# A change to a kernel

A Trainium2 kernel in raw Bass. Each change is traced through the code before it is run; then its result is given, and at the end why.

## The inputs

From the reference program:

~~~python
D_MODEL = 2048
BATCH = 1
SEQ = 256
DEPTH = 1
D_CONV = D_MODEL // 2
CONV_GROUPS = 16
CONV_WIDTH = 3
D_ATTN = D_MODEL - D_CONV
N_HEADS = 8
HEAD_DIM = D_ATTN // N_HEADS
D_MIX = D_CONV + D_ATTN
D_IN = 4 * D_CONV + 4 * D_ATTN
MOBA_BLOCK = 256
MOBA_TOPK = 3
Q_CHUNK = 64
EPS = 1e-6
CONV_WIDTH_2 = D_MODEL // 2
CONV_KERNEL = 31
SSM_WIDTH = D_MODEL // 2
SSM_GROUP = 16
SSM_GROUPS = SSM_WIDTH // SSM_GROUP
SSM_STATE = 64
N_BRANCHES = 2
IN_WIDTH = 2 * CONV_WIDTH_2 + SSM_WIDTH + N_BRANCHES * D_MODEL
PEER_HEADS = 8
PEER_KEYS = 128
PEER_EXPERTS = PEER_KEYS * PEER_KEYS
PEER_QDIM = 256
PEER_HALF = PEER_QDIM // 2
PEER_TOPK = 16
PEER_TOKEN_BLOCK = 128
RMS_EPS = 1e-6
LN_EPS = 1e-5
DT_MIN = 1e-3
DT_MAX = 1e-1
_drawn_inputs = setup_inputs
def setup_inputs(seed=0):
    out = dict(first_inputs(seed))
    for name, value in second_inputs(seed + 1).items():
        if name != "x":
            out[name + "_2"] = value
    return out
def setup_inputs(seed=0):
    import zlib
    import numpy as np
    out = dict(_drawn_inputs(seed))
    spreads = {}
    factors = {'norm_mix_2': 3.772,
     'b_gate_2': 26.162,
     'conv_b_dw_2': 13.373,
     'conv_ln_g_2': 13.105,
     'conv_ln_b_2': 24.348,
     'ssm_a_re_2': 64.0,
     'ssm_a_im_2': 19.653,
     'ssm_log_dt_2': 20.602,
     'ssm_b_re_2': 31.662,
     'ssm_b_im_2': 31.44,
     'ssm_c_re_2': 32.6,
     'ssm_c_im_2': 30.749,
     'norm_final_2': 20.167,
     'norm_ffn_2': 13.841}
    for name, (base, spread) in spreads.items():
        noise = np.random.default_rng([zlib.crc32(name.encode()), seed]).standard_normal(out[name].shape)
        drawn = base * np.exp(spread * noise) if base else spread * noise
        out[name] = __import__('jax').numpy.asarray(drawn.astype(out[name].dtype))
    for name, factor in factors.items():
        out[name] = (out[name] * factor).astype(out[name].dtype)
    return out
~~~

## The kernel

This version passes the check below. Parts that the changes do not touch are left out, as marked.

~~~python
from contextlib import ExitStack, contextmanager
import concourse.bass as bass
import concourse.mybir as mybir
F32 = mybir.dt.float32
F32R = mybir.dt.float32r
I32 = mybir.dt.int32
U32 = mybir.dt.uint32
ALU = mybir.AluOpType
ACT = mybir.ActivationFunctionType
AX_X = mybir.AxisListType.X
P = 128
T = 256
TT = T // P
D = 2048
KD = D // P
HALF = D // 2
KH = HALF // P
HEADS = 8
HEAD_DIM = P
# ... lines 20 to 27 left out
PEER_H, PEER_K, KEYS = 8, 16, 128
HEAD_PARTS = ((0, 1), (1, 4), (4, 8))
# ... lines 30 to 43 left out
ROW = [row_of(s) for s in range(4 * PICKS)]
# ... lines 45 to 47 left out
SLAB = 2048
NSLAB = 4
NHIGH = 2
PSLOTS = 2
SQ = 4
TILE_IN = 0
TILE_OUT = TILE_IN + 64
TILE_IN2 = TILE_OUT + 16
TILE_GATE = TILE_IN2 + 24
TILE_CV = TILE_IN2 + 56
TILE_VG = TILE_CV + 16
TILE_OUT2 = TILE_VG + 32
TILE_WQ = TILE_OUT2 + 16
TILES = TILE_WQ + 16
# ... lines 62 to 77 stand in the diff
    return SPLIT_SLABS[i]
Q0, K0, V0, ZA0, HC0, CG0, BG0, ZC0 = range(0, 64, 8)
GLU0, SIG0, SSM0, GA0, CONV0, LNSQ0 = 0, 8, 16, 24, 8, 56
def gb(n):
    return 40 + n if n < KH else n - KH
def val(u):
    return (8, 12, 48, 52)[u % 4]
BRANCH = [("glu", 0), ("sig", 0), ("glu", 1), ("sig", 1), *(("ssm", n) for n in range(4)),
          *((kind, n) for n in range(2, 8) for kind in ("glu", "sig")), *(("ssm", n) for n in range(4, 8))]
BRANCH_SLAB = {"glu": 0, "sig": KH, "ssm": 2 * KH}
BRANCH_SLOT = {"glu": GLU0, "sig": SIG0, "ssm": SSM0}
SUBT0 = 16
TOPK0 = 48
C_NORM, C_MIX, C_FFN, C_COUT, C_AOUT, C_CONV, C_QG, C_KG = 0, 16, 32, 48, 56, 64, 88, 89
C_GATE, C_CB, C_LNG, C_LNB, C_SKIP = 128, 160, 168, 176, 184
# ... lines 93 to 99 left out
class Chain:
    def __init__(self, eng, sem):
        self.eng, self.sem, self.n, self.base = eng, sem, 0, 0
    def step(self, ins):
        ins.then_inc(self.sem, 1)
        self.n += 1
    def wait(self, but=0):
        self.eng.wait_ge(self.sem, self.base + (self.n - but))
# ... lines 108 to 112 left out
        before = self.n
# ... lines 114 to 118 left out
def build(nc, d):
    ctx = ExitStack()
    with ctx:
        def sb(name, shape, dt=F32):
            return ctx.enter_context(nc.sbuf_tensor(name, shape, dt))
        def sem(name):
            return ctx.enter_context(nc.semaphore(name))
        with nc.sbuf_tensor("weight_low", [P, NSLAB, SLAB], F32R) as w_low, \
                nc.sbuf_tensor("operand_parts", [P, 2, KD, T], F32R) as o_parts, \
                nc.sbuf_tensor("weight_high", [P, NHIGH, SLAB], F32R) as w_high:
            pass
        w_raw = sb("weight_raw", [P, NSLAB, SLAB])
        opnd = sb("operand", [P, 2, KD, T])
        rows_high = sb("rows_high", [P, NHIGH, SLAB])
# ... lines 133 to 141 left out
        norm_ws, params = scan_ws[:, 0:2048], scan_ws[:, 3072:3584]
# ... lines 143 to 149 left out
        normed_in = slots[:, 24:40, :]
# ... lines 151 to 154 left out
        def slot(s, n=1):
            if isinstance(s, int):
                return slots_f[:, s * T:(s + n) * T]
            return slots_f[:, bass.ds(s * T, n * T)]
# ... lines 159 to 195 left out
        rows = [rows_high[:, n, :] for n in range(2)] + [rows_a[:, n * D:(n + 1) * D] for n in range(2)] \
            + [slots_f[:, n * D:(n + 1) * D] for n in range(3, 6)] + [w_raw[:, n, :] for n in range(MORE_ROWS)]
        ps_p = ps[:, 0:PSLOTS, 0:T]
        ps_w = ps[:, 0:PSLOTS, :].rearrange("p a (c t) -> p a c t", c=2)
        ps_m = ps[:, 2:4, :]
        ps_n, ps_s, ps_pt, ps_o = ps[:, 4, :], ps[:, 5, 0:384], ps[:, 6, 0:384], ps[:, 7, 0:T]
        ps_v = ps[:, 0:4, :]
        ps_bu = [ps[:, bank, :] for bank in (4, 5, 6, 7)]
        x_in = [sem(f"x_in{g}") for g in range(4)]
        raw_landed = [sem(f"raw_landed{b}") for b in range(NSLAB)]
        params_in, ssm_in, b_in, c_in, subk_in, gain_in = (sem(n) for n in ("params_in", "ssm_in", "b_in", "c_in", "subk_in", "gain_in"))
        consts_ready, mask_ready, c_signed = sem("consts_ready"), sem("mask_ready"), sem("c_signed")
        consts_set, mask_set = sem("consts_set"), sem("mask_set")
# ... lines 209 to 215 stand in the diff
        squared, sq_summed, acc_summed = sem("squared"), sem("sq_summed"), sem("acc_summed")
        rooted, rstd_ready, h_scaled = sem("rooted"), sem("rstd_ready"), sem("h_scaled")
        dve_step = sem("dve_step")
        bdiag_ready, powers_ready = sem("bdiag_ready"), sem("powers_ready")
        head_squared, head_summed, qk_ready, v_copied, v_turned, v_ready = (
            sem(n) for n in ("head_squared", "head_summed", "qk_ready", "v_copied", "v_turned", "v_ready"))
        scores_done, nmax_ready, exp_ready, probs_ready, probs_turned, pt_ready, out_done, out_ready = (
            sem(n) for n in ("scores_done", "nmax_ready", "exp_ready", "probs_ready", "probs_turned", "pt_ready",
                             "out_done", "out_ready"))
        half_read, zc_silu = sem("half_read"), sem("zc_silu")
        za_silu, yconv_raw, y_final = sem("za_silu"), sem("yconv_raw"), sem("y_final")
        scanned, z_ready, conv_done, centred, ln_scaled, conv_act = (
            sem(n) for n in ("scanned", "z_ready", "conv_done", "centred", "ln_scaled", "conv_act"))
        val_gated, merged = sem("val_gated"), sem("merged")
        picks_ready, best_ready, best_exp, dots_ready, gelu_ready, w_ready, diag_ready = (
            sem(n) for n in ("picks_ready", "best_ready", "best_exp", "dots_ready", "gelu_ready", "w_ready", "diag_ready"))
        zero_ready = sem("zero_ready")
        gathered = [sem(f"gathered{n}") for n in range(ROWS)]
        row_free = [sem(f"row_free{n}") for n in range(ROWS)]
        v_summed, v_read, y_ready, out_squared, out_rooted, normed, stored = (
            sem(n) for n in ("v_summed", "v_read", "y_ready", "out_squared", "out_rooted", "normed", "stored"))
# ... lines 237 to 249 left out
        def _(sp):
            for g in range(4):
                sp.dma_start(x_t[:, 4 * g:4 * g + 4, :], d["x"][:, 4 * g:4 * g + 4, :]).then_inc(x_in[g], 16)
            w_in, w_out, w_in2, w_val, w_gate, w_cv, w_out2, w_q = (d[n] for n in (
                "w_in", "w_out", "w_in_2", "ssm_w_val_2", "ssm_w_gate_2", "conv_w_out_2", "w_out_2", "peer_w_q_2"))
            def load(w, slab, last_tile):
                at = len(slab_ends)
                if at >= NSLAB:
                    sp.wait_ge(proj_done, slab_ends[at - NSLAB])
                sp.dma_start(w_raw[:, at % NSLAB, :], w[slab]).then_inc(raw_landed[at % NSLAB], 16)
                slab_ends.append(last_tile)
            slab_ends = []
            for t in range(32):
                if t == NSLAB:
                    sp.dma_start(b_nat, d["ssm_b"]).then_inc(b_in, 16)
                load(w_in, 4 * KH + t, TILE_IN + t + 1)
            for part in (0, 2, 1, 3):
                for t in range(KH):
                    load(w_in, part * KH + t, TILE_IN + len(slab_ends) + 1)
# ... lines 269 to 273 left out
            for t, (kind, n) in enumerate(BRANCH):
                load(w_in2, BRANCH_SLAB[kind] + n, TILE_IN2 + t + 1)
            for t in range(32):
                load(w_in2, 3 * KH + t, TILE_GATE + t + 1)
            for j in range(8):
                load(w_cv, j, TILE_CV + 2 * j + 2)
            for u in range(8):
                for m, w in enumerate((w_val, w_gate)):
# ... lines 282 to 296 left out
                    sp.dma_start(d["out"][0, t * P:(t + 1) * P, cols], y_tok[:, t, cols]).then_inc(stored, 16)
            sp.wait_ge(stored, 16 * 2 * TT)
        @block.gpsimd
        def _(pool):
            nc.gpsimd.memset(ident[:, :], 0.0).then_inc(consts_set, 1)
            nc.gpsimd.memset(ones[:, :], 1.0).then_inc(consts_ready, 1)
            pool.wait_ge(consts_set, 1)
            nc.gpsimd.affine_select(out=ident[:, :], in_=ident[:, :], compare_op=ALU.not_equal, fill=1.0, base=0,
                                    pattern=[[-1, P]], channel_multiplier=1).then_inc(consts_ready, 1)
            nc.gpsimd.memset(mask, 0.0).then_inc(mask_set, 1)
            pool.wait_ge(mask_set, 1)
            for lo in (0, 2 * P):
# ... lines 309 to 314 stand in the diff
            nc.gpsimd.memset(zero_row, 0.0).then_inc(zero_ready, 1)
            def gather(s, col, table):
                b = ROW[s]
                if USES[s] > 0:
                    pool.wait_ge(row_free[b], USES[s])
                nc.gpsimd.indirect_dma_start(
                    rows[b], None, table, bass.IndirectOffsetOnAxis(ap=picks[:, col:col + 1], axis=0),
                ).then_inc(gathered[b], 16)
            for t in range(TT):
                for v, table in ((0, d["peer_u_2"][0]), (1, d["peer_v_2"][0])):
                    parts = [(*heads, n + 1) for n, heads in enumerate(HEAD_PARTS)] if t == v == 0 \
                        else [(0, PEER_H, len(HEAD_PARTS) + t)]
                    for first, last, ready in parts:
                        pool.wait_ge(picks_ready, ready)
                        for i in range(first * PEER_K, last * PEER_K):
                            s = (2 * t + v) * PICKS + i
                            if UNPACED <= s < EARLY_PICKS:
                                slab = SLAB_WQ + slab_before(s)
                                pool.wait_ge(raw_landed[slab % NSLAB], 16 * (slab // NSLAB + 1))
                            if s == EARLY_PICKS:
                                pool.wait_ge(proj_done, TILES)
                            gather(s, t * PICKS + i, table)
        @block.tensor
        def _(pe):
            slabs = []
            def tile(tile0, t, operand, order=None, ready=None):
                kts = operand.shape[1]
                per = SLAB // kts // P
                n = t % per
                if n == 0:
                    pe.wait_ge(raw_landed[len(slabs) % NSLAB], 16 * (len(slabs) // NSLAB + 1))
                    slabs.append(tile0 + t)
                w = w_raw[:, (len(slabs) - 1) % NSLAB, :].rearrange("p (k n) -> p k n", k=kts)[:, :, n * P:(n + 1) * P]
                pe.wait_ge(proj_freed, tile0 + t + 1)
                order = list(range(kts)) if order is None else order
                for k in order:
                    if ready is not None:
                        pe.wait_ge(*ready(k))
                    mm = nc.tensor.matmul(ps_p[:, t % PSLOTS, :], w[:, k, :], operand[:, k, :], start=(k == order[0]),
                                          stop=(k == order[-1]))
                mm.then_inc(proj_done, 1)
            def split_product(i, sub=0, kts=KD, order=None, ready=None, place=lambda k: k):
                per = SLAB // kts // P
                t = split_tile(i) - (per - 1) + sub
# ... lines 359 to 366 stand in the diff
                pe.wait_ge(proj_freed, t + 1)
                for k in order:
                    if ready is not None:
# ... lines 370 to 376 stand in the diff
            def wide_product(i, order=None, ready=None, place=lambda k: k):
                t = split_tile(i)
                slabs.append(t)
                high = w_high[:, i % NHIGH, :].rearrange("p (k n) -> p k n", k=KD)
                low = w_low[:, split_slab(i) % NSLAB, :].rearrange("p (k n) -> p k n", k=KD)
                out = ps_w[:, t % PSLOTS]
                order = list(range(KD)) if order is None else order
                pe.wait_ge(w_high_ready, i + 1)
                pe.wait_ge(proj_freed, t + 1)
                for k in order:
# ... lines 387 to 393 stand in the diff
            def keep_clock(n):
                for _ in range(n):
                    nc.tensor.matmul(ps_s[:, 0:P], ones[:, :], ident[:, :], start=True, stop=True)
            def misc_bank(m, first):
                pe.wait_ge(misc_freed, m if first else m - 1)
                return ps_m[:, m % 2, :]
            def sum_square(n, count, q0, r):
                if n == 0 and r > 1:
                    pe.wait_ge(rooted, r - 1)
                pe.wait_ge(squared, q0 + n + 1)
                nc.tensor.matmul(ps_n[:, 0:T], ones[:, :], sq[:, n % SQ, :], start=(n == 0),
# ... lines 405 to 414 left out
            for n in [*range(0, 8, 2), *range(8, KD)]:
                if n < 8:
                    pe.wait_ge(x_paired, n // 2 + 1)
                elif n < 12:
# ... lines 419 to 424 left out
            for t in range(24):
                if t < PLAIN:
                    tile(TILE_IN, t, normed_in, ready=(lambda k: (h_scaled, k + 1)) if t == 0 else None)
                else:
                    wide_product(split_in(t), ready=(lambda k: k + 1) if t == PLAIN else None)
# ... lines 430 to 455 left out
            for t in range(8):
                wide_product(split_in(56 + t))
                for n in range(4):
                    if t < 2:
                        sum_square(4 * t + n, KH, 16, 10)
                    elif t in (4, 5):
                        sum_square(4 * (t - 4) + n, KH, 24, 11)
            for t in range(16):
                if t == 0:
                    pe.wait_ge(proj_freed, freed(TILE_OUT))
                wide_product(SPLIT_OUT + t, order=[*range(KH, KD), *range(KH)],
                              ready=(lambda k: KD + (k - KH if k >= KH else k + KH) + 1) if t == 0 else None)
# ... lines 468 to 478 left out
            pe.wait_ge(proj_freed, freed(TILE_IN2))
            def ssm_inputs(a):
                pe.wait_ge(proj_freed, freed(TILE_IN2 + BRANCH.index(("ssm", a)) + 1))
# ... lines 482 to 492 left out
                pe.wait_ge(c_signed, 1)
                for n in range(4):
                    a = 4 * half + n
                    pe.wait_ge(skip_ready, a + 1)
                    nc.tensor.matmul(ps_bu[n][:, 0:T].rearrange("p (j k) -> p j k", j=CHUNK), skip_diag[:, n, :],
                                     slot(SSM0 + a).rearrange("p (k j) -> p j k", j=CHUNK), start=True, stop=False, skip_group_check=True)
                    for c in range(2):
                        for j in range(4):
                            mm = nc.tensor.matmul(ps_bu[n][32 * j:32 * j + 32, 0:T].rearrange("p (j k) -> p j k", j=CHUNK), ct[:, c, a, 32 * j:32 * j + 32],
                                                  xs[:, :, c, 4 * n + j, :], start=False, stop=(c == 1), skip_group_check=True)
                    mm.then_inc(cy_done, 1)
# ... lines 504 to 513 stand in the diff
                split_product(SPLIT_GATE + t)
                if t == SSM_OUT:
                    pe.wait_ge(bu_freed, 16)
                    ssm_outputs(0)
                elif SSM_IN <= t < SSM_IN + 4:
                    ssm_inputs(t - SSM_IN + 4)
                elif t == LN_MEAN:
                    pe.wait_ge(conv_done, 1)
                    pe.wait_ge(rooted, 12)
                    pe.wait_ge(bu_freed, 32)
                    for n in range(KH):
                        mm = nc.tensor.matmul(ps_n[:, 0:T], ones[:, :], slot(CONV0 + n), start=(n == 0), stop=(n == KH - 1))
                    mm.then_inc(centred, 1)
                elif t == LN_VAR:
# ... lines 528 to 532 left out
            for t in range(16):
                tile(TILE_CV, t, slots[:, CONV0:CONV0 + KH, :], ready=(lambda k: (conv_act, k + 1)) if t == 0 else None)
# ... lines 535 to 537 left out
            for i in range(16):
                for m in range(2):
                    split_product(SPLIT_VG + i, m, KH, ready=(lambda k: O_Z + k + 1) if i == m == 0 else None)
            pe.wait_ge(proj_freed, freed(TILE_OUT2))
            for t in range(16):
                wide_product(SPLIT_OUT2 + t, ready=(lambda k: O_OUT2 + k + 1) if t == 0 else None, place=lambda k: (k + KH) % KD)
# ... lines 544 to 563 left out
            for n in range(16):
                tile(TILE_WQ, n, op_b, ready=(lambda k: (h_scaled, 2 * KD + k + 1)) if n == 0 else None)
# ... lines 566 to 587 left out
                                          skip_group_check=True)
                mm.then_inc(v_summed, 1)
        @block.scalar
        def _(act):
            def act_copy(dst, src):
                return nc.scalar.activation(dst, src, ACT.Copy)
            act.dma_start(params, d["params"]).then_inc(params_in, 16)
            act.dma_start(ssm_raw, d["ssm_rates"]).then_inc(ssm_in, 16)
            act.wait_ge(eps_ready, 2)
            def split_high(i):
                s = split_slab(i)
                act.wait_ge(raw_landed[s % NSLAB], 16 * (s // NSLAB + 1))
# ... lines 600 to 605 stand in the diff
                nc.scalar.activation(sq[:, n % SQ, :], src, ACT.Square).then_inc(squared, 1)
            def root(r, q_end, width, eps=eps_c, summed=sq_summed):
                act.wait_ge(summed, q_end)
                if r > 1:
                    act.wait_ge(rstd_ready, r - 1)
                nc.scalar.activation(sdev[:, 0:T], ps_n[:, 0:T], ACT.Sqrt, bias=eps, scale=1.0 / width).then_inc(rooted, 1)
            def half_out(t):
                act.wait_ge(proj_done, TILE_IN + t + 1)
                act_copy(slot(t), ps_w[:, t % PSLOTS, 0, :]).then_inc(half_read, 1)
            def read_out(tile0, n, dst, func=ACT.Copy, **kw):
                act.wait_ge(proj_done, tile0 + (n + 1))
                return nc.scalar.activation(dst, ps_p[:, n % PSLOTS, :], func, **kw).then_inc(proj_freed, 1)
# ... lines 618 to 626 left out
            split_high(split_in(PLAIN))
            for k in range(KD):
                act.wait_ge(h_scaled, k + 1)
                act_copy(o_high[:, k, :], normed_in[:, k, :]).then_inc(o_high_ready, 1)
            split_high(split_in(PLAIN + 1))
            for t in range(24):
                if t >= PLAIN:
                    half_out(t)
                    split_high(split_in(t + 2))
            act.wait_ge(proj_freed, freed(24))
            def head_inputs(head):
# ... lines 638 to 640 left out
                act_copy(att_v, slot(head + V0)).then_inc(v_copied, 1)
            def one_head(head):
                act.wait_ge(head_summed, head + 1)
                act.wait_ge(rstd_ready, head + 1)
                nc.scalar.activation(sdev, ps_n, ACT.Sqrt, bias=eps_c, scale=1.0 / HEAD_DIM).then_inc(rooted, 1)
                t = 24 + 4 * head
                half_out(t)
                split_high(split_in(t + 2))
                half_out(t + 1)
                split_high(split_in(t + 3))
                for j, (lo, hi) in enumerate(((0, P), (P, 3 * P))):
                    act.wait_ge(nmax_ready, head + 1)
                    nc.scalar.activation(att_p[:, lo:hi], att_s[:, lo:hi], ACT.Exp, bias=att_nmax[:, j:j + 1],
                                         scale=HEAD_DIM ** -0.5, accum_out=att_sum[:, j:j + 1]).then_inc(exp_ready, 1)
                half_out(t + 2)
                split_high(split_in(t + 4))
                act.wait_ge(probs_turned, head + 1)
                act_copy(att_pt, ps_pt).then_inc(pt_ready, 1)
# ... lines 659 to 661 left out
                split_high(split_in(t + 5))
                act.wait_ge(proj_freed, freed(24))
                act.wait_ge(out_done, head + 1)
                act_copy(slot(head + Q0), ps_o).then_inc(out_ready, 1)
# ... lines 666 to 673 left out
            for t in range(8):
                if t == 4:
                    act.wait_ge(yconv_raw, 1)
                for n in range(4):
                    if t < 2:
                        square(4 * t + n, 16, slot(Q0 + 4 * t + n))
                    elif t in (4, 5):
# ... lines 681 to 684 left out
                split_high(split_in(56 + t + 2))
# ... lines 686 to 689 left out
                elif t == 2:
                    nc.scalar.activation(slot(ZA0, KH), slot(ZA0, KH), ACT.Silu).then_inc(za_silu, 1)
                elif t == 5:
# ... lines 693 to 695 left out
            for k in range(KD):
                if k == 0:
                    act.wait_ge(proj_done, TILE_OUT)
                    act.wait_ge(y_final, 1)
                elif k >= KH:
                    act.wait_ge(y_final, k - KH + 2)
                src, dst = (Q0 + k, KH + k) if k < KH else (HC0 + k - KH, k - KH)
                act_copy(o_high[:, dst, :], slot(src)).then_inc(o_high_ready, 1)
                if k == 2:
                    conv_gate(7)
                elif k == KH + 3:
                    split_high(SPLIT_OUT + 1)
            def out_squares(tile0, split0, q0, beside=None):
                for n in range(KD):
                    if n == KD - 1:
                        nc.scalar.activation(small[:, 52:53], eps_c, ACT.Sqrt)
                    if n < KD - 2:
                        split_high(split0 + n + 2)
                    act.wait_ge(proj_freed, freed(tile0 + n + 1))
# ... lines 715 to 717 left out
            def ssm_matrices(n):
                if 4 <= n < 8:
                    u = n - 4
                    act.wait_ge(misc_done, M_B + u + 1)
                    act_copy(bt[:, u // 2, 4 * (u % 2):4 * (u % 2) + 4, :].rearrange("p a b -> p (a b)"),
                             ps_m[:, u % 2, :]).then_inc(misc_freed, 1)
                elif n == 12:
                    act.wait_ge(c_in, 16)
                    c_im = ct[:, 1].rearrange("p a b -> p (a b)")
                    nc.scalar.activation(c_im, c_im, ACT.Copy, scale=-1.0).then_inc(c_signed, 1)
            out_squares(TILE_OUT, SPLIT_OUT, 32, ssm_matrices)
            root(12, 1, D, summed=acc_summed)
            for k in range(KD):
                act.wait_ge(h_scaled, KD + k + 1)
                act_copy(o_high[:, k, :], normed_in[:, k, :]).then_inc(o_high_ready, 1)
            def ssm_inputs(a):
                act.wait_ge(bu_done, a + 1)
                for j in range(4):
                    act_copy(xs[:, :, :, (4 * a + j) % HPAIRS, :].rearrange("p j c k -> p c j k"),
                             ps_bu[j].rearrange("p (c k j) -> p c j k", c=2, k=CHUNKS)).then_inc(bu_freed, 1)
            def skip_matrix(a):
                nc.scalar.activation(skip_diag[:, a % 4, :], ident[:, :], ACT.Copy, scale=params[:, C_SKIP + a:C_SKIP + a + 1]).then_inc(skip_ready, 1)
            def ssm_gelu(a):
                act.wait_ge(cy_done, a + 1)
                nc.scalar.activation(slot(SSM0 + a).rearrange("p (k j) -> p k j", j=CHUNK),
                                     ps_bu[a % 4][:, 0:T].rearrange("p (j k) -> p k j", j=CHUNK),
                                     ACT.Gelu_apprx_tanh).then_inc(z_ready, 1)
            def z_high(a):
                act.wait_ge(z_ready, a + 1)
# ... lines 747 to 770 stand in the diff
                    for a in range(4):
                        ssm_gelu(a)
                elif t == LN_MEAN:
                    act.wait_ge(centred, 1)
                    nc.scalar.activation(sdev[:, 0:T], ps_n[:, 0:T], ACT.Copy, scale=1.0 / HALF).then_inc(rooted, 1)
                elif t == LN_SQUARE:
                    act.wait_ge(centred, 2)
                    for k in range(KH):
                        nc.scalar.activation(slot(LNSQ0 + k), slot(CONV0 + k), ACT.Square).then_inc(squared, 1)
                elif t == LN_VAR:
                    root(14, 56, HALF, ln_eps_c)
                elif t == LN_OUT:
                    for k in range(KH):
                        act.wait_ge(ln_scaled, k + 1)
                        nc.scalar.activation(slot(CONV0 + k), slot(CONV0 + k), ACT.Silu,
                                             bias=params[:, C_LNB + k:C_LNB + k + 1]).then_inc(conv_act, 1)
            for t in range(16):
                read_out(TILE_CV, t, conv_out(t).rearrange("p a t -> p (a t)"))
                if t < 4:
                    z_high(t)
                elif t < 8:
                    skip_matrix(t)
                elif t in (11, 13):
                    split_high(SPLIT_VG + (t - 11) // 2)
# ... lines 795 to 798 left out
            def merged_high(n):
                act.wait_ge(merged, n + 1)
                act_copy(o_high[:, (n + KH) % KD, :], slot(GA0 + n)).then_inc(o_high_ready, 1)
            for t in range(32):
# ... lines 803 to 805 left out
                read_out(TILE_VG, t, slot(val(u) + m), ACT.Copy if m < 2 else ACT.Sigmoid)
                if t % 2 == 1:
                    split_high(SPLIT_VG + t // 2 + 2)
# ... lines 809 to 811 left out
            act.wait_ge(proj_done, TILE_OUT2)
# ... lines 813 to 816 left out
            def scores_out(h):
                m = M_S[h]
                act.wait_ge(misc_done, m + 1)
                act_copy(x_f.rearrange("p (t a) -> p t a", t=TT)[:, :, 2 * h * KEYS:2 * (h + 1) * KEYS],
                         ps_m[:, m % 2, :].rearrange("p (t a) -> p t a", t=TT)).then_inc(misc_freed, 1)
            def tokens_out(u):
                act.wait_ge(misc_done, M_TOK[u] + 1)
                dst, t, g = (y_tok, h_tok)[u // 8], (u // 4) % 2, u % 4
                act_copy(dst[:, t, 512 * g:512 * g + 512], ps_m[:, M_TOK[u] % 2, :]).then_inc(misc_freed, 1)
            for u in range(8):
                tokens_out(u)
            for n in range(16):
                read_out(TILE_WQ, n, slot(n))
# ... lines 830 to 837 left out
            for t in range(TT):
# ... lines 839 to 841 left out
                for i in range(0, PICKS, 2):
# ... lines 843 to 845 left out
                    nc.scalar.activation(diag[:, i // 2 % 16, :], ident[:, :], ACT.Copy,
                                         scale=pick_w[:, t * P + i:t * P + i + 1]).then_inc(diag_ready, 1)
# ... lines 848 to 851 left out
                nc.scalar.activation(out_sd[:, t:t + 1], out_ss[:, t:t + 1], ACT.Sqrt, bias=eps_c, scale=1.0 / D).then_inc(out_rooted, 1)
# ... lines 853 to 855 left out
        def _(dve):
# ... lines 857 to 867 left out
            for n in range(4):
                v.tensor_tensor(x_sq[:, n, :], x_t[:, 12 + n, :], x_t[:, 12 + n, :], ALU.mult).then_inc(x_squared, 1)
            dve.wait_ge(params_in, 16)
            def sum_out(t):
                if t < PLAIN:
                    dve.wait_ge(proj_done, TILE_IN + t + 1)
                    v.tensor_copy(slot(t), ps_p[:, t % PSLOTS, :]).then_inc(proj_freed, 1)
                else:
                    dve.wait_ge(half_read, t - PLAIN + 1)
                    v.tensor_tensor(slot(t), slot(t), ps_w[:, t % PSLOTS, 1, :], ALU.add).then_inc(proj_freed, 1)
            def input_tile(t):
# ... lines 879 to 884 stand in the diff
            def invert_root(r):
                dve.wait_ge(rooted, r)
                v.reciprocal(rstd[:, 0:T], sdev[:, 0:T]).then_inc(rstd_ready, 1)
                dve.wait_ge(rstd_ready, r)
            def scale_residual(r, c0, operand):
                invert_root(r)
                for k in range(KD):
                    v.scalar_tensor_tensor(out=operand[:, k, :], in0=x_t[:, k, :], scalar=params[:, k + c0:k + c0 + 1],
                                           in1=rstd[:, 0:T], op0=ALU.mult, op1=ALU.mult).then_inc(h_scaled, 1)
            scale_residual(1, C_NORM, normed_in)
            for k in range(KD):
                dve.wait_ge(o_high_ready, k + 1)
                v.tensor_tensor(o_low[:, k, :], normed_in[:, k, :], o_high[:, k, :], ALU.subtract).then_inc(o_low_ready, 1)
# ... lines 898 to 995 left out
            while n < CHUNK:
# ... lines 997 to 999 left out
                for c, (p, q, op) in enumerate(((by_re, by_im, ALU.subtract), (by_im, by_re, ALU.add))):
# ... lines 1001 to 1012 left out
            for c, (p, q, op) in enumerate(((f_re, f_im, ALU.subtract), (f_im, f_re, ALU.add))):
# ... lines 1014 to 1023 left out
            def conv_tap(tap):
                lag = 2 - tap
                for n in range(KH):
                    w = params[:, C_CONV + tap * KH + n:C_CONV + tap * KH + n + 1]
# ... lines 1028 to 1036 left out
            for head in range(HEADS):
# ... lines 1038 to 1041 left out
                for c, (s0, gain) in enumerate(((Q0, C_QG), (K0, C_KG))):
                    v.scalar_tensor_tensor(out=att_qk[:, c * T:(c + 1) * T], in0=slot(head + s0),
                                           scalar=params[:, gain:gain + 1], in1=rstd[:, c * T:(c + 1) * T],
# ... lines 1045 to 1056 left out
                for j, (lo, hi) in enumerate(((0, P), (P, 3 * P))):
# ... lines 1058 to 1064 left out
                elif head == HEADS - 1:
# ... lines 1066 to 1073 left out
            def norm_branch(r, s0, c0, tile=None):
                invert_root(r)
                for n in range(KH):
                    if n == 4 and tile is not None:
                        sum_out(tile)
                    own.step(v.scalar_tensor_tensor(out=slot(s0 + n), in0=slot(s0 + n), scalar=params[:, c0 + n:c0 + n + 1],
# ... lines 1080 to 1087 left out
            split_low(split_in(63))
# ... lines 1089 to 1094 left out
            split_low(SPLIT_OUT)
# ... lines 1096 to 1098 left out
            for k in range(KD):
                src, dst = (Q0 + k, KH + k) if k < KH else (HC0 + k - KH, k - KH)
                dve.wait_ge(o_high_ready, KD + k + 1)
                v.tensor_tensor(o_low[:, dst, :], slot(src), o_high[:, dst, :], ALU.subtract).then_inc(o_low_ready, 1)
                if k == 4:
                    gated(7)
            split_low(SPLIT_OUT + 1)
            def add_residual(tile0, split0, q0):
                for n in range(KD + 2):
                    if n < KD:
                        dve.wait_ge(proj_done, tile0 + n + 1)
# ... lines 1110 to 1114 left out
                    elif n > 3:
# ... lines 1116 to 1118 left out
                    if n < KD - 2:
                        split_low(split0 + n + 2)
            add_residual(TILE_OUT, SPLIT_OUT, 32)
            scale_residual(12, C_MIX, normed_in)
            def operand_low(count, src, dst):
                dve.wait_ge(o_high_ready, count)
                v.tensor_tensor(o_low[:, dst, :], src, o_high[:, dst, :], ALU.subtract).then_inc(o_low_ready, 1)
            own.wait()
            dve.wait_ge(h_scaled, 2 * KD)
# ... lines 1128 to 1157 left out
            def conv(first, count, low, lags):
                for n in range(first, first + count):
                    dve.wait_ge(proj_freed, freed(TILE_IN2 + BRANCH.index(("sig", n)) + 1))
                    own.step(v.tensor_tensor(slot(GLU0 + n), slot(GLU0 + n), slot(SIG0 + n), ALU.mult))
                for lag in range(TAPS2):
                    for n in range(first, first + count):
                        own.wait(count - 1)
                        w = params[:, C_TAP + (TAPS2 - 1 - lag) * KH + n:C_TAP + (TAPS2 - 1 - lag) * KH + n + 1]
                        u, y = slot(GLU0 + n), slot(CONV0 + n)
                        if lag == 0:
                            own.step(v.tensor_scalar(y, u, w, params[:, C_CB + n:C_CB + n + 1], ALU.mult, ALU.add))
# ... lines 1169 to 1171 left out
                    if lag in lags:
                        split_low(SPLIT_GATE + low + lags.index(lag))
# ... lines 1174 to 1180 left out
            def scale_conv():
# ... lines 1182 to 1184 left out
                for n in range(KH):
                    v.scalar_tensor_tensor(out=slot(CONV0 + n), in0=slot(CONV0 + n), scalar=params[:, C_LNG + n:C_LNG + n + 1],
                                           in1=ln_rstd, op0=ALU.mult, op1=ALU.mult).then_inc(ln_scaled, 1)
            def gate_conv(u):
                dve.wait_ge(proj_freed, freed(TILE_CV + 2 * u + 2))
                own.step(v.tensor_tensor(slots[:, GA0 + 2 * u:GA0 + 2 * u + 2, :], slots[:, GA0 + 2 * u:GA0 + 2 * u + 2, :],
                                         conv_out(2 * u, 2), ALU.mult))
            def beside_scan(j):
                if j in LOW_STEPS:
                    split_low(SPLIT_GATE + 19 + LOW_STEPS.index(j))
                elif j == 5:
                    centre()
                elif j == 10:
                    scale_conv()
            def gate_values(u):
                dve.wait_ge(proj_freed, freed(TILE_VG + 4 * u + 4))
                own.do(v.tensor_tensor(slot(val(u), 2), slot(val(u), 2), slot(val(u) + 2, 2), ALU.mult))
                v.tensor_tensor(slot(gb(2 * u), 2), slot(gb(2 * u), 2), slot(val(u), 2), ALU.mult).then_inc(val_gated, 1)
                dve.wait_ge(val_gated, u + 1)
                own.wait()
                v.tensor_tensor(slot(GA0 + 2 * u, 2), slot(GA0 + 2 * u, 2), slot(gb(2 * u), 2), ALU.add).then_inc(merged, 2)
            def merged_low(n):
                operand_low(O_OUT2 + n + 1, slot(GA0 + n), (n + KH) % KD)
# ... lines 1208 to 1217 stand in the diff
            conv(6, 2, 12, LOW_LAGS[2])
            v.tensor_copy(small[:, 43:44], small[:, 0:1]).then_inc(conv_done, 1)
            scan(1)
            split_low(SPLIT_VG)
            for a in range(4, 8):
                operand_low(O_Z + a + 1, slot(SSM0 + a), a)
            split_low(SPLIT_VG + 1)
            for u in range(4, 8):
                gate_conv(u)
            for u in range(8):
                split_low(SPLIT_VG + 2 * u + 2)
# ... lines 1229 to 1231 left out
                split_low(SPLIT_VG + 2 * u + 3)
# ... lines 1233 to 1240 left out
            def best16(src, val, idx):
                n = range(len(src))
                for half in range(2):
                    at = slice(8 * half, 8 * half + 8)
                    for m in n:
                        own.step(v.max(val[m][:, at], src[m]))
                    own.wait()
                    for m in n:
                        own.step(v.max_index(idx[m][:, at], val[m][:, at], src[m]))
                    if half == 0:
                        for m in n:
                            own.step(v.match_replace(src[m], val[m][:, at], src[m], -3.0e38))
# ... lines 1253 to 1263 left out
            def experts(t, first, last):
                own.wait()
                dve.wait_ge(zero_ready, 1)
                n, at = (last - first) * PEER_K, slice(first * PEER_K, last * PEER_K)
                keys = slice(first * 2 * PEER_K, last * 2 * PEER_K)
                own.step(v.tensor_scalar(tk_hi[:, at], tk_pos[:, at], 4, None, ALU.logical_shift_right))
                own.step(v.tensor_scalar(tk_lo[:, at], tk_pos[:, at], 15, None, ALU.bitwise_and))
                own.do(v.tensor_copy(tk_if[:, keys], tk_iu[:, keys]))
                own.step(v.tensor_copy(tk_hif[:, at], tk_hi[:, at]))
                own.do(v.tensor_copy(tk_lof[:, at], tk_lo[:, at]))
# ... lines 1274 to 1276 left out
                for c, (pos, e) in enumerate(((tk_hif, tk_e1), (tk_lof, tk_e2))):
                    own.do(v.tensor_tensor(hot, pos[:, at].unsqueeze(2).broadcast_to([P, n, 16]),
                                           iota16.unsqueeze(1).broadcast_to([P, n, 16]), ALU.is_equal))
                    own.do(v.tensor_tensor(hot4, hot4, i4[:, :, c, :].unsqueeze(2).broadcast_to([P, last - first, PEER_K, 16]), ALU.mult))
                    own.do(v.tensor_reduce(e[:, at], hot, AX_X, ALU.add))
                ids = picks[:, t * P + first * PEER_K:t * P + last * PEER_K]
                ins = v.scalar_tensor_tensor(out=ids, in0=tk_e1[:, at], scalar=float(KEYS), in1=tk_e2[:, at], op0=ALU.mult, op1=ALU.add)
# ... lines 1284 to 1292 left out
            def dot_row(t, i):
                s = 2 * t * PICKS + i
                b, at = ROW[s], t * P + i
                dve.wait_ge(gathered[b], 16 * (USES[s] + 1))
                v.scalar_tensor_tensor(out=rows[b], in0=rows[b], scalar=1.0, in1=h_tok[:, t, :], op0=ALU.mult,
                                       op1=ALU.mult, accum_out=dots[:, at:at + 1]).then_inc(row_free[b], 1)
# ... lines 1299 to 1306 left out
            def add_row(t, i):
                s = (2 * t + 1) * PICKS + i
                b, at = ROW[s], t * P + i
                dve.wait_ge(gathered[b], 16 * (USES[s] + 1))
                v.scalar_tensor_tensor(out=y_tok[:, t, :], in0=rows[b], scalar=pick_w[:, at:at + 1], in1=y_tok[:, t, :],
# ... lines 1312 to 1344 left out
            for i in range(1, PICKS, 2):
# ... lines 1346 to 1348 left out
                elif i == 8 * PEER_H + 7:
# ... lines 1350 to 1352 left out
            for i in range(PICKS):
                if i == 8:
                    finish(0)
                elif i == 12:
# ... lines 1357 to 1364 left out
_DIRECT = ["w_in", "w_out", "w_in_2", "conv_w_out_2", "ssm_w_val_2", "ssm_w_gate_2", "w_out_2", "peer_w_q_2", "peer_u_2", "peer_v_2",
           "norm_final_2"]
_IN_SLABS = ("w_in", "w_out", "w_in_2", "conv_w_out_2", "ssm_w_val_2", "ssm_w_gate_2", "w_out_2", "peer_w_q_2")
def in_slabs(w):
    kts = w.shape[0] // P
    n = SLAB // kts
    return w.reshape(kts, P, w.shape[1] // n, n).transpose(2, 1, 0, 3).reshape(-1, P, SLAB)
def by_partition(a):
    return a.reshape(-1, P).T
def turned(inputs, np):
    params = np.zeros((P, 512), np.float32)
    columns = {C_NORM: "norm_gain", C_MIX: "norm_mix_2", C_FFN: "norm_ffn_2", C_COUT: "conv_out_gain", C_AOUT: "attn_out_gain",
               C_CONV: "conv_w", C_QG: "q_norm_gain", C_KG: "k_norm_gain", C_GATE: "b_gate_2", C_CB: "conv_b_dw_2",
               C_LNG: "conv_ln_g_2", C_LNB: "conv_ln_b_2", C_SKIP: "ssm_d_2", C_TAP: "conv_w_dw_2"}
    for c, name in columns.items():
        a = by_partition(inputs[name][0])
        params[:, c:c + a.shape[1]] = a
# ... lines 1382 to 1387 left out
    for n, name in enumerate(("ssm_c_re_2", "ssm_c_im_2")):
# ... lines 1389 to 1391 left out
    return {"x": inputs["x"][0].T.reshape(KD, P, T).transpose(1, 0, 2), "params": params, "ssm_rates": rates, "ssm_b": b, "ssm_c": c,
            "peer_sub_keys_2": inputs["peer_sub_keys_2"][0].transpose(3, 0, 1, 2).reshape(P, 16, KEYS)}
def kernel(**inputs):
# ... lines 1395 to 1401 left out
    for name, a in laid_out.items():
        a = np.ascontiguousarray(a)
        arrays[f"in_{name}"] = a
        aps[name] = nc.dram_tensor(f"in_{name}", a.shape, mybir.dt.from_np(a.dtype), kind="ExternalInput").ap()
    aps["out"] = nc.dram_tensor("out_y", (1, T, D), F32, kind="ExternalOutput").ap()
# ... lines 1407 to 1409 left out
~~~

## The check

Each version is built for the chip and then run in the instruction-level simulator with its race detector on. The run must end, and the outputs must be finite and agree with the reference within bounds. A version can fail by a data race, a semaphore race, a deadlock, NaN or inf, wrong values, a read of memory that it has not written, or a refusal by the build. The simulator fills memory that was never written with NaN and refuses most reads of bytes that still belong to an earlier tile.

## Change 1, to the kernel above

~~~diff
--- before.py
+++ after.py
@@ -62,16 +62,19 @@
 PLAIN = 2
 SPLIT_OUT = 64 - PLAIN
 SPLIT_BRANCH = SPLIT_OUT + 16
-SPLIT_GATE = SPLIT_BRANCH + 4
+SPLIT_GATE = SPLIT_BRANCH + 22
 SPLIT_VG = SPLIT_GATE + 32
 SPLIT_OUT2 = SPLIT_VG + 16
-SPLIT_AT = 6
-SPLIT_SLABS = [*range(PLAIN, 80), *range(80 + SPLIT_AT, 80 + SPLIT_AT + 4), *range(80 + 24, 80 + 56), *range(80 + 56 + 8, 80 + 56 + 8 + 32)]
-SPLIT_TILES = [*range(TILE_IN + PLAIN, TILE_IN2), *range(TILE_IN2 + SPLIT_AT, TILE_IN2 + SPLIT_AT + 4), *range(TILE_GATE, TILE_CV),
+PLAIN2 = 2
+SPLIT_SLABS = [*range(PLAIN, 80), *range(80 + PLAIN2, 80 + 56), *range(80 + 56 + 8, 80 + 56 + 8 + 32)]
+SPLIT_TILES = [*range(TILE_IN + PLAIN, TILE_IN2), *range(TILE_IN2 + PLAIN2, TILE_CV),
                *range(TILE_VG + 1, TILE_OUT2, 2), *range(TILE_OUT2, TILE_WQ)]
+LOW_BY_DMA = [*range(SPLIT_BRANCH, SPLIT_GATE), *range(SPLIT_GATE, SPLIT_VG, 2)]
 O_OUT, O_GATE, O_Z, O_OUT2 = KD, 2 * KD, 3 * KD, 3 * KD + KH
 def split_in(t):
     return t - PLAIN
+def lows_by_vector(i):
+    return i + 1 - sum(j <= i for j in LOW_BY_DMA)
 def split_tile(i):
     return SPLIT_TILES[i]
 def split_slab(i):
@@ -209,7 +212,8 @@
         eps_ready = sem("eps_ready")
         x_paired, x_squared = sem("x_paired"), sem("x_squared")
         proj_done, proj_freed = sem("proj_done"), sem("proj_freed")
-        w_high_ready, w_low_ready = sem("w_high_ready"), sem("w_low_ready")
+        w_high_ready, w_low_ready, minus_high = sem("w_high_ready"), sem("w_low_ready"), sem("minus_high")
+        low_landed = [sem(f"low_landed{n}") for n in range(NHIGH)]
         o_high_ready, o_low_ready = sem("o_high_ready"), sem("o_low_ready")
         misc_done, misc_freed = sem("misc_done"), sem("misc_freed")
         bu_done, bu_freed, cy_done, skip_ready = sem("bu_done"), sem("bu_freed"), sem("cy_done"), sem("skip_ready")
@@ -309,6 +313,12 @@
                 nc.gpsimd.affine_select(out=mask[:, lo:lo + P], in_=mask[:, lo:lo + P], compare_op=ALU.is_ge,
                                         fill=-3.0e38, base=0, pattern=[[-1, P]],
                                         channel_multiplier=1).then_inc(mask_ready, 1)
+            for n, i in enumerate(LOW_BY_DMA):
+                t = split_tile(i) - TILE_IN2
+                kind, m = BRANCH[t] if t < len(BRANCH) else ("gate", t - len(BRANCH))
+                pool.wait_ge(minus_high, n + 1)
+                nc.gpsimd.dma_start(w_high[:, i % NHIGH, :], d["w_in_2"][BRANCH_SLAB.get(kind, 3 * KH) + m],
+                                    accum_op=ALU.add).then_inc(low_landed[i % NHIGH], 16)
             pool.wait_ge(merged, KD)
             nc.gpsimd.iota(iota16, pattern=[[1, 16]], base=0, channel_multiplier=0,
                            allow_small_or_imprecise_dtypes=True).then_inc(zero_ready, 1)
@@ -359,8 +369,9 @@
                 if sub == 0:
                     slabs.append(t)
                 at = split_slab(i) % NSLAB
-                high, low = (w.rearrange("p (k n) -> p k n", k=kts)[:, :, sub * P:(sub + 1) * P]
-                             for w in (w_high[:, i % NHIGH, :], w_low[:, at, :]))
+                by_dma = i in LOW_BY_DMA
+                parts = (w_low[:, at, :], w_high[:, i % NHIGH, :]) if by_dma else (w_high[:, i % NHIGH, :], w_low[:, at, :])
+                high, low = (w.rearrange("p (k n) -> p k n", k=kts)[:, :, sub * P:(sub + 1) * P] for w in parts)
                 out = ps_p[:, (t - TILE_IN) % PSLOTS, :]
                 order = list(range(kts)) if order is None else order
                 pe.wait_ge(w_high_ready, i + 1)
@@ -370,7 +381,10 @@
                         pe.wait_ge(o_low_ready, ready(k))
                     nc.tensor.matmul(out, high[:, k, :], o_high[:, place(k), :], start=(k == order[0]), stop=False)
                     nc.tensor.matmul(out, high[:, k, :], o_low[:, place(k), :], start=False, stop=False)
-                pe.wait_ge(w_low_ready, i + 1)
+                if by_dma:
+                    pe.wait_ge(low_landed[i % NHIGH], 16 * sum(j <= i and (i - j) % NHIGH == 0 for j in LOW_BY_DMA))
+                else:
+                    pe.wait_ge(w_low_ready, lows_by_vector(i))
                 for k in order:
                     mm = nc.tensor.matmul(out, low[:, k, :], o_high[:, place(k), :], start=False, stop=(k == order[-1]))
                 mm.then_inc(proj_done, 1)
@@ -387,7 +401,7 @@
                     if ready is not None:
                         pe.wait_ge(o_low_ready, ready(k))
                     nc.tensor.matmul(out, high[:, k, :], o_parts[:, :, place(k), :], start=(k == order[0]), stop=False)
-                pe.wait_ge(w_low_ready, i + 1)
+                pe.wait_ge(w_low_ready, lows_by_vector(i))
                 for k in order:
                     mm = nc.tensor.matmul(out[:, 1, :], low[:, k, :], o_high[:, place(k), :], start=False, stop=(k == order[-1]))
                 mm.then_inc(proj_done, 1)
@@ -504,10 +518,10 @@
             pe.wait_ge(misc_freed, M_B + 4)
             first = BRANCH.index(("ssm", 0)) + 1
             for t in range(len(BRANCH)):
-                if SPLIT_AT <= t < SPLIT_AT + 4:
-                    split_product(SPLIT_BRANCH + t - SPLIT_AT, ready=(lambda k: O_GATE + k + 1) if t == SPLIT_AT else None)
+                if t < PLAIN2:
+                    tile(TILE_IN2, t, normed_in, ready=(lambda k: (h_scaled, KD + k + 1)) if t == 0 else None)
                 else:
-                    tile(TILE_IN2, t, normed_in, ready=(lambda k: (h_scaled, KD + k + 1)) if t == 0 else None)
+                    split_product(SPLIT_BRANCH + t - PLAIN2, ready=(lambda k: O_GATE + k + 1) if t == PLAIN2 else None)
                 if first <= t < first + 4:
                     ssm_inputs(t - first)
             for t in range(32):
@@ -600,6 +614,23 @@
                 if i >= NHIGH:
                     act.wait_ge(proj_done, split_tile(i - NHIGH) + 1)
                 act_copy(w_high[:, i % NHIGH, :], w_raw[:, s % NSLAB, :]).then_inc(w_high_ready, 1)
+            def split_minus_high(i):
+                s = split_slab(i)
+                act.wait_ge(raw_landed[s % NSLAB], 16 * (s // NSLAB + 1))
+                act.wait_ge(proj_done, split_tile(i - NHIGH) + 1)
+                nc.scalar.activation(w_high[:, i % NHIGH, :], w_raw[:, s % NSLAB, :], ACT.Copy, scale=-1.0).then_inc(minus_high, 1)
+            def split_in_place(i):
+                s = split_slab(i)
+                act_copy(w_low[:, s % NSLAB, :], w_raw[:, s % NSLAB, :]).then_inc(w_high_ready, 1)
+            def read_and_split(i, tile0, n, dst, func=ACT.Copy, **kw):
+                if i in LOW_BY_DMA:
+                    split_minus_high(i)
+                    read_out(tile0, n, dst, func, **kw)
+                    split_in_place(i)
+                else:
+                    read_out(tile0, n, dst, func, **kw)
+                    if i < SPLIT_VG:
+                        split_high(i)
             def square(n, q0, src):
                 if q0 + n >= SQ:
                     act.wait_ge(sq_summed, q0 if n < SQ else q0 + n - SQ + 1)
@@ -747,24 +778,16 @@
                 act_copy(o_high[:, a, :], slot(SSM0 + a)).then_inc(o_high_ready, 1)
             first = BRANCH.index(("ssm", 0)) + 1
             for t, (kind, n) in enumerate(BRANCH):
-                read_out(TILE_IN2, t, slot(BRANCH_SLOT[kind] + n), ACT.Sigmoid if kind == "sig" else ACT.Copy)
-                if t in (SPLIT_AT - 3, SPLIT_AT - 2):
-                    split_high(SPLIT_BRANCH + t - SPLIT_AT + 3)
-                elif t in (SPLIT_AT, SPLIT_AT + 1):
-                    split_high(SPLIT_BRANCH + t - SPLIT_AT + 2)
+                read_and_split(SPLIT_BRANCH + t, TILE_IN2, t, slot(BRANCH_SLOT[kind] + n), ACT.Sigmoid if kind == "sig" else ACT.Copy)
                 if first <= t < first + 4:
                     ssm_inputs(t - first)
                 elif first + 4 <= t < first + 8:
                     if t == first + 4:
                         act.wait_ge(rstd_ready, 12)
                     skip_matrix(t - first - 4)
-                if t >= len(BRANCH) - 2:
-                    split_high(SPLIT_GATE + t - (len(BRANCH) - 2))
             for t in range(32):
                 dst = slot(GA0 + t) if t < KD else slot(gb(t - KD))
-                read_out(TILE_GATE, t, dst, ACT.Sigmoid, bias=params[:, C_GATE + t:C_GATE + t + 1])
-                if t < 30:
-                    split_high(SPLIT_GATE + t + 2)
+                read_and_split(SPLIT_GATE + t + 2, TILE_GATE, t, dst, ACT.Sigmoid, bias=params[:, C_GATE + t:C_GATE + t + 1])
                 if SSM_IN <= t < SSM_IN + 4:
                     ssm_inputs(t - SSM_IN + 4)
                 elif t == SSM_OUT + 1:
@@ -879,6 +902,8 @@
                 sum_out(t - 2)
                 split_low(split_in(t))
             def split_low(i):
+                if i in LOW_BY_DMA:
+                    return
                 s = split_slab(i)
                 dve.wait_ge(w_high_ready, i + 1)
                 v.tensor_tensor(w_low[:, s % NSLAB, :], w_raw[:, s % NSLAB, :], w_high[:, i % NHIGH, :], ALU.subtract).then_inc(w_low_ready, 1)
@@ -1208,10 +1233,7 @@
             for k in range(KD):
                 operand_low(O_GATE + k + 1, normed_in[:, k, :], k)
             conv(0, 1, 0, ())
-            split_low(SPLIT_BRANCH)
             conv(1, 1, 0, ())
-            for n in range(1, 4):
-                split_low(SPLIT_BRANCH + n)
             scan(0)
             conv(2, 2, 0, LOW_LAGS[0])
             conv(4, 2, 5, LOW_LAGS[1])
~~~

### Trace

1. The hunks, in order.
- Constants: SPLIT_BRANCH = 78, SPLIT_GATE = 100, SPLIT_VG = 132, SPLIT_OUT2 = 148, PLAIN2 = 2. LOW_BY_DMA = 78..99, then 100, 102, ..., 130, 38 entries. New `lows_by_vector`.
- Semaphores: `minus_high`, `low_landed[0..1]`.
- Pool: 38 accumulate DMAs from `w_in_2` into `w_high[:, i % 2, :]`.
- PE `split_product`: high and low swap buffers when `by_dma`; wait on `low_landed` or `lows_by_vector(i)`.
- PE `wide_product`: `w_low_ready` count becomes `lows_by_vector(i)`.
- PE branch loop: t = 0, 1 plain, t = 2..23 split.
- ACT: `split_minus_high`, `split_in_place`, `read_and_split`.
- ACT branch and gate loops call `read_and_split`.
- DVE `split_low` returns early for DMA splits; four calls are removed.

2. Indices. TILE_IN2 = 80, TILE_GATE = 104, TILE_CV = 136, TILE_VG = 152, TILE_OUT2 = 184. SPLIT_TILES has 78 entries (2..79), 54 (82..135), 16 (153..183 odd), 16 (184..199): 164. SPLIT_SLABS has 78, 54 (82..135), 32 (144..175): 164. So i = 78 gives tile 82, slab 82; i = 100 gives 104; i = 131 gives 135; i = 132 gives tile 153, slab 144. In the pool loop, i = 78 gives t = 2, `("glu", 1)`, DRAM slab 1, the same as `load(w_in2, BRANCH_SLAB[kind] + n, ...)` for t = 2. For i = 100, t = 24, `("gate", 0)`, slab 24 = `3 * KH + 0`. For i = 130, t = 54, slab 24 + 30. The tables agree with the loads.

3. ACT order. Branch t = 0: i = 78, t = 1: i = 79, t = 23: i = 101. Gate t = 0: i = 102, t = 29: i = 131, t = 30, 31: i = 132, 133, which fail `i < SPLIT_VG` and are only read out. Each i in 78..131 raises `w_high_ready` once, by `split_in_place` or `split_high`, in increasing i, so `pe.wait_ge(w_high_ready, i + 1)` stays aligned. `minus_high` rises once per LOW_BY_DMA entry in list order, and `pool.wait_ge(minus_high, n + 1)` matches it.

4. Counts. `lows_by_vector(77)` = 78; (101) = 102 − 23 = 79; (131) = 132 − 38 = 94; (132) = 95. DVE increments only for non-DMA i, in increasing order, so 101 is the 79th. The removed DVE calls take `dve.wait_ge(w_high_ready, 79..82)` with them; these guarded only the removed subtractions. For `low_landed`: i = 78 waits 16 on slot 0, i = 79 waits 16 on slot 1, i = 99 waits 16 × 11 = 176 on slot 1, i = 130 waits 16 × 27 = 432 on slot 0. Can two DMAs share one semaphore in flight? DMA i + 2 waits for `minus_high`, whose copy waits for `proj_done >= split_tile(i) + 1`, which follows PE's wait on DMA i. One DMA per semaphore at a time.

5. Deadlock? `split_minus_high(78)` waits `proj_done >= split_tile(76) + 1 = 79` and `raw_landed` for slab 82, which SP loads after `proj_done >= 79`. Both precede tile 80. For i = 80 the wait is `proj_done >= 83` (tile 82), which needs `w_high_ready >= 79` from t = 0, DMA 78, and `proj_freed >= 83`. The offset of `proj_freed` (`freed`) is left out; the same pair of waits existed for split tiles before, and read-outs of tiles 80 and 81 precede this point on ACT. Pool reaches the loop after the mask setup, and `pool.wait_ge(merged, KD)` comes after it. No cycle is found.

6. `w_high` hazards. ACT writes −w, the DMA waits on `minus_high`, PE waits on `low_landed`, and the next writer waits on `proj_done` of tile i. `split_high(101)` on slot 1 waits for tile 103 (i = 99), which closes the hand-over from DMA to vector splits.

7. In-place copy. `w_low` is allocated first in a scope that closes at once, and `w_raw` has the same shape and is allocated first afterwards; the DVE line `tensor_tensor(w_low[...], w_raw[...], w_high[...])` treats them as one region. `split_in_place(i)` then overwrites the slab that `split_minus_high(i)` read. The accesses are on ACT: read of `w_raw` by the scaled copy, then `read_out` with its wait on `proj_done`, then read and write of the slab. No wait on `minus_high` stands before `split_in_place`. Is this write-after-read unordered? The Trainium skill, page "PSUM — Partial Sum Buffer", states that the ScalarE queue is strict FIFO; it does not state that a later write waits for an earlier read to complete. One instruction lies between them. The `read_out` wait is `proj_done >= tile0 + n + 1`, for i = 78 a value of 81; tile 80 does not depend on the `minus_high` copy, so no semaphore chain orders the pair. Both stream 2048 columns in the same direction. A race report is possible here but not shown certain. The `raw_landed` wait for `split_in_place` is inherited from `split_minus_high` on the same sequencer, and SP's reload waits for `proj_done` of the tile itself.

8. Legality of the new DMA. `w_high` is declared F32R and `w_in_2` is float32 from `mybir.dt.from_np`. The Trainium skill, page "DMA: Bandwidth & Descriptors", says accumulate and cast both require GpSimd, and that a float32r destination always counts as a cast. The DMA is issued from `nc.gpsimd`, which meets each rule alone. The same page gives the Collective Compute unit, which performs adds, a maximum element count of 2048; each row is SLAB = 2048, at the limit and not over it. On cast and accumulate in one DMA the Trainium skill does not say. The bytes it accumulates onto are written under the name `w_high` by `split_minus_high` before the DMA starts.

9. Values. `w_high` holds round(−w) after the scaled copy; adding w gives the residual w − round(w) if rounding is symmetric in sign. `w_low` holds round(w). The swapped tuple makes `high` = `w_low` and `low` = `w_high`. PE computes high·o_high + high·o_low + low·o_high, as before. If the casting DMA rounded the source before adding, the residual would be 0 and 38 tiles would lose their low term; the order of cast and add is not printed. The `ready` lambda at t == PLAIN2 waits `o_low_ready >= O_GATE + k + 1`, and `o_high` is not rewritten before `z_high`, during TILE_CV, after tile 135.

10. Weighing. No fault is certain on every schedule. First in time comes a possible build refusal of the casting, accumulating DMA; then the ACT write-after-read of step 7; then a lost residual from step 9. The riskiest new access is the accumulate DMA into `w_high`, closed by `pool.wait_ge(minus_high, n + 1)` before it and `pe.wait_ge(low_landed[i % NHIGH], ...)` after it. The forecast is a pass, with moderate confidence.

Verdict before the run: it passes the check (chance of passing: 52 in 100).

### Result

The version passed the check. It also gave the right result on a Trainium2 chip.

## Why change 1 passed

A near version read memory that it had not written, or went out of bounds:

~~~text
RuntimeError: Attempt to read data for sbuf tensor rows_high (id: 11) accessed memory that's potentially conflicting with
  - weight_high (line 131, 
~~~

From that version to this one:

~~~diff
--- before.py
+++ after.py
@@ -318,5 +318,5 @@
                 kind, m = BRANCH[t] if t < len(BRANCH) else ("gate", t - len(BRANCH))
                 pool.wait_ge(minus_high, n + 1)
-                nc.gpsimd.dma_start(rows_high[:, i % NHIGH, :], d["w_in_2"][BRANCH_SLAB.get(kind, 3 * KH) + m],
+                nc.gpsimd.dma_start(w_high[:, i % NHIGH, :], d["w_in_2"][BRANCH_SLAB.get(kind, 3 * KH) + m],
                                     accum_op=ALU.add).then_inc(low_landed[i % NHIGH], 16)
             pool.wait_ge(merged, KD)
~~~

The most fragile line is the new accumulating DMA. With `accum_op=ALU.add` the destination is read as well as written, so its name matters. `w_high` (the tensor `weight_high`) is allocated in the scope that closes at once, and `rows_high` has the same shape `[P, NHIGH, SLAB]` and comes third in the same order afterwards; the message confirms that the two overlap. `split_minus_high` writes −w under the name `w_high`, and `pool.wait_ge(minus_high, n + 1)` orders the DMA after that write.

The near version aimed the DMA at `rows_high[:, i % NHIGH, :]`. It waited on the same semaphore, but the bytes had last been written as `weight_high`, so the read was refused: "read data for sbuf tensor rows_high ... potentially conflicting with weight_high". The message names the two tensors, not the instruction; the DMA is the only line that differs. The rule comes from the message and the check: most reads of bytes that still belong to another tensor are refused, and this one was.

With `w_high` as destination, the ACT writer, the DMA and the PE reader in `parts` all use one name, ordered by `minus_high` and `low_landed[i % NHIGH]`. A chip result for the near version is not shown.

The trace in hindsight. The forecast was right. Step 8 decided it: the accumulated bytes "are written under the name `w_high`" before the DMA starts, which is the point the near version broke. The counts 164, 79, 94, 95, 176 and 432 hold on recount.

The pass settles the refusal doubt of step 8 and shows no race reported for step 7. The right result on the chip shows that the values of step 9 come out right, but not the order of cast and add in the DMA; step 7's ordering on the chip has only that result behind it. Step 5 rested on the left-out `freed`; step 7 inferred the aliasing of `w_low` and `w_raw` from allocation order, and the DVE line it cites does not show that aliasing. Step 8 applied the 2048-element limit of the Collective Compute unit to this DMA.

To carry over. When a change adds an accumulating DMA into SBUF bytes that carry two tensor names, treat the destination as a read: check that it uses the name under which those bytes were last written, and that a wait on that write precedes the DMA.
